# A change to a kernel

A Trainium2 kernel in raw Bass. Each change is traced through the code before it is run; then its result is given, and at the end why.

## The inputs

From the reference program:

~~~python
D_MODEL = 1024
BATCH = 1
SEQ = 512
DEPTH = 2
DEC_BATCH = 8
DEC_SEQ = 4
PAST_LEN = 4096
PAGE_SIZE = 128
ML_HEADS = 4
ML_DK = 64
ML_DV = 64
ML_W = ML_HEADS * ML_DV
GD_HEADS = 4
GD_DK = 128
GD_DV = 128
GD_KW = GD_HEADS * GD_DK
GD_VW = GD_HEADS * GD_DV
GD_CONV = 4
GD_CONV_CH = 2 * GD_KW + GD_VW
HG_HEADS = 4
HG_DK = 64
HG_DV = 64
HG_W = HG_HEADS * HG_DV
MIX_W = ML_W + GD_VW + HG_W
D_FF = -(-8 * D_MODEL // (3 * 256)) * 256
CHUNK = 64
EPS = 1e-6
NEG = -1e30
IN_SIZES = (ML_HEADS * ML_DK, ML_HEADS * ML_DK, ML_W, ML_W, ML_HEADS, ML_HEADS,
            GD_KW, GD_KW, GD_VW, GD_VW, GD_HEADS, GD_HEADS,
            HG_HEADS * HG_DK, HG_HEADS * HG_DK, HG_W, HG_W)
IN_WIDTH = sum(IN_SIZES)
kernel_name = 'hymba_style_mlstm_gdn_hgrn2_step'
_drawn_inputs = setup_inputs
def setup_inputs(seed: int = 0) -> dict:
    key = jax.random.key(seed)
    ks = jax.random.split(key, 24)
    f32 = jnp.float32
    def nrm(k, shape, scale):
        return jax.random.normal(k, shape, f32) * scale
    dt = jnp.exp(jax.random.uniform(ks[14], (DEPTH, GD_HEADS), f32, math.log(1e-3), math.log(0.1)))
    return {
        'x_prompt': nrm(ks[0], (BATCH, SEQ, D_MODEL), 1.0),
        'x_sample': nrm(ks[1], (DEC_BATCH, DEC_SEQ, D_MODEL), 1.0),
        'state_mlstm_C': nrm(ks[2], (DEPTH, DEC_BATCH, ML_HEADS, ML_DK, ML_DV), 0.1),
        'state_mlstm_n': jnp.abs(nrm(ks[3], (DEPTH, DEC_BATCH, ML_HEADS, ML_DK), 0.1)),
        'state_mlstm_m': nrm(ks[4], (DEPTH, DEC_BATCH, ML_HEADS), 0.5),
        'state_gdn_S': nrm(ks[5], (DEPTH, DEC_BATCH, GD_HEADS, GD_DK, GD_DV), 0.1),
        'state_gdn_conv': nrm(ks[6], (DEPTH, DEC_BATCH, GD_CONV - 1, GD_CONV_CH), 1.0),
        'state_hgrn_S': nrm(ks[7], (DEPTH, DEC_BATCH, HG_HEADS, HG_DK, HG_DV), 0.3),
        'norm1_w': 1.0 + nrm(ks[8], (DEPTH, D_MODEL), 0.02),
        'w_in': nrm(ks[9], (DEPTH, D_MODEL, IN_WIDTH), D_MODEL ** -0.5),
        'ml_i_bias': nrm(ks[10], (DEPTH, ML_HEADS), 0.1),
        'ml_f_bias': 3.0 + 3.0 * jax.random.uniform(ks[11], (DEPTH, ML_HEADS), f32),
        'ml_norm_w': 1.0 + nrm(ks[12], (DEPTH, ML_DV), 0.02),
        'gd_conv_w': nrm(ks[13], (DEPTH, GD_CONV, GD_CONV_CH), GD_CONV ** -0.5),
        'gd_A_log': jnp.log(jax.random.uniform(ks[15], (DEPTH, GD_HEADS), f32, 1.0, 16.0)),
        'gd_dt_bias': dt + jnp.log(-jnp.expm1(-dt)),
        'gd_norm_w': 1.0 + nrm(ks[16], (DEPTH, GD_DV), 0.02),
        'hg_lower_bounds': nrm(ks[17], (DEPTH, HG_HEADS * HG_DK), 0.1),
        'hg_norm_w': 1.0 + nrm(ks[18], (DEPTH, HG_DV), 0.02),
        'w_out': nrm(ks[19], (DEPTH, MIX_W, D_MODEL), MIX_W ** -0.5),
        'norm2_w': 1.0 + nrm(ks[20], (DEPTH, D_MODEL), 0.02),
        'w_gate_up': nrm(ks[21], (DEPTH, D_MODEL, 2 * D_FF), D_MODEL ** -0.5),
        'w_down': nrm(ks[22], (DEPTH, D_FF, D_MODEL), D_FF ** -0.5),
        'final_norm_w': 1.0 + nrm(ks[23], (D_MODEL,), 0.02),
    }
def setup_inputs(seed=0):
    import zlib
    import numpy as np
    out = dict(_drawn_inputs(seed))
    spreads = {}
    factors = {'ml_norm_w': 13.414,
     'gd_norm_w': 12.957,
     'hg_norm_w': 7.52,
     'norm2_w': 2.942,
     'final_norm_w': 8.462}
    for name, (base, spread) in spreads.items():
        noise = np.random.default_rng([zlib.crc32(name.encode()), seed]).standard_normal(out[name].shape)
        drawn = base * np.exp(spread * noise) if base else spread * noise
        out[name] = __import__('jax').numpy.asarray(drawn.astype(out[name].dtype))
    for name, factor in factors.items():
        out[name] = (out[name] * factor).astype(out[name].dtype)
    return out
~~~

## The kernel

This version passes the check below. Parts that the changes do not touch are left out, as marked.

~~~python
from contextlib import ExitStack, contextmanager
import numpy as np
import concourse.bass as bass
from concourse import mybir
F32 = mybir.dt.float32
F32R = mybir.dt.float32r
U32 = mybir.dt.uint32
ALU = mybir.AluOpType
ACT = mybir.ActivationFunctionType
AX = mybir.AxisListType
P = 128
D, SEQ, DEPTH, NSEQ, DSEQ = 1024, 512, 2, 8, 4
SAMP = NSEQ * DSEQ
TOK = SEQ + SAMP
HALF = TOK // 2
NT = SEQ // P + 1
H = 4
DKM, DKG, DKH = 64, 128, 64
CONV = 4
GT = 3 * H * DKG // P
KT = D // P
FF = 2816
FT = FF // P
MIX = H * (DKM + DKG + DKH)
EPS = 1e-6
# ... lines 26 to 29 left out
GROUP = 520
# ... lines 31 to 33 left out
LI, LF, GG, BETA = 0, 4, 8, 12
ARENA = 21240
SLOTS = 11
# ... lines 37 to 73 left out
    sig = Signals(nc)
# ... lines 75 to 83 left out
class Memory:
    def __init__(self, nc, stack, const_at, n_const):
# ... lines 86 to 91 left out
        self.bank = [stack.enter_context(nc.psum_tensor(f"bank{i}", [P, 512], F32)) for i in range(8)]
# ... lines 93 to 96 left out
        self.hT = self.take(KT, TOK)
# ... lines 98 to 110 left out
        self.silu = self.take(4, HALF)
# ... lines 112 to 115 left out
        self.colw = self.take(64)
# ... lines 117 to 150 left out
    def c(self, name, rows=P):
        at, n = self.const_at[name]
        return self.const[0:rows, at:at + n]
# ... lines 154 to 157 left out
def setup_phase(nc, m, d):
# ... lines 159 to 163 left out
    with phase(nc) as (sig, block):
# ... lines 165 to 218 left out
        def _(act):
            nc.scalar.preload_act_table_set(EXP_LN)
            act.wait_ge(sig["bounds_shifted"], DEPTH)
            act.activation(pr, m.lb, ACT.Exp).then_inc(sig["bounds_exp"], 1)
# ... lines 223 to 230 left out
def three_passes(pe, out, wH, wL, hH, hL, first, last):
    pe.matmul(out, wH, hH, start=first, stop=False)
    pe.matmul(out, wH, hL, start=False, stop=False)
    return pe.matmul(out, wL, hH, start=False, stop=last)
def rows_of(w, one, k, cols):
    return w[one, k * P:(k + 1) * P, cols].rearrange("o p n -> (o p) n")
class Slabs:
    def __init__(self, sig, raw, high, low):
        self.sig, self.raw, self.highs, self.lows = sig, raw, high, low
        self.slots = raw.shape[1]
    def all_free(self, pe):
        for s in range(self.slots):
            pe.sem_inc(self.sig[f"slot{s}_used"], 1)
    def all_split(self, dve):
        for s in range(self.slots):
            dve.sem_inc(self.sig[f"slot{s}_split"], 1)
# ... lines 247 to 252 left out
    def high(self, act, s, n, width=512, freed=None):
        act.wait_ge(self.sig[f"slot{s}_loaded"], 16 * n + 16)
        act.wait_ge(*(freed or (self.sig[f"slot{s}_used"], n + 1)))
        act.copy(self.highs[:, s, 0:width], self.raw[:, s, 0:width]).then_inc(self.sig[f"slot{s}_high"], 1)
    def low(self, dve, s, n, width=512):
        dve.wait_ge(self.sig[f"slot{s}_high"], n + 1)
        dve.tensor_tensor(self.lows[:, s, 0:width], self.raw[:, s, 0:width],
                          self.highs[:, s, 0:width].bitcast(F32), ALU.subtract
                          ).then_inc(self.sig[f"slot{s}_split"], 1)
    def wait(self, pe, s, n):
        pe.wait_ge(self.sig[f"slot{s}_split"], n + 2)
    def used(self, s):
        return self.sig[f"slot{s}_used"]
HALF_OF = (slice(0, HALF), slice(HALF, TOK))
def norm_square(act, m, sig, k, sq):
    act.activation(sq, m.x[:, k], ACT.Square).then_inc(sig["squares"], 1)
def norm_sum(dve, m, sig, k, sq):
    if k < KT:
        dve.wait_ge(sig["squares"], k + 1)
        if k > 3:
            dve.wait_ge(sig["square_sum"], k - 3)
        total, more = sq[k % 2], sq[k]
    else:
        dve.wait_ge(sig["square_sum"], KT - 2)
        total, more = sq[0], sq[1]
    dve.tensor_tensor(total, total, more, ALU.add).then_inc(sig["square_sum"], 1)
def norm_total(pe, m, sig, total):
    pe.wait_ge(sig["square_sum"], KT - 1)
    for half in range(2):
        pe.matmul(m.bank[half][:, 0:HALF], m.c("ones"), total[:, HALF_OF[half]], start=True, stop=True
                  ).then_inc(sig["total"], 1)
def norm_rstd(act, m, sig, rstd):
    for half in range(2):
        act.wait_ge(sig["total"], half + 1)
        act.activation(rstd[:, HALF_OF[half]], m.bank[half][:, 0:HALF], ACT.Ln, scale=1.0 / D, bias=EPS
                       ).then_inc(sig["rstd_ln"], 1)
    act.wait_ge(sig["rstd_ln"], 2)
    act.activation(rstd, rstd, ACT.Exp, scale=-0.5).then_inc(sig["rstd"], 1)
class Moving:
    def __init__(self, sig, made, high, low):
        self.sig, self.made, self.highs, self.lows = sig, made, high, low
    def high(self, act, k, wait=True):
        if wait:
            act.wait_ge(self.sig["h_made"], k + 1)
        act.copy(self.highs[:, k], self.made[:, k]).then_inc(self.sig["h_high"], 1)
    def low(self, dve, k, base=0):
        dve.wait_ge(self.sig["h_high"], base + k + 1)
        dve.tensor_tensor(self.lows[:, k], self.made[:, k], self.highs[:, k].bitcast(F32), ALU.subtract
                          ).then_inc(self.sig["h_split"], 1)
def norm_apply(dve, m, sig, h, w, rstd, behind, base=0):
    dve.wait_ge(sig["rstd"], 1)
    for k in range(KT + 1):
        if k < KT:
            dve.scalar_tensor_tensor(out=h.made[:, k], in0=m.x[:, k], scalar=w[:, k:k + 1], in1=rstd,
                                     op0=ALU.mult, op1=ALU.mult).then_inc(sig["h_made"], 1)
        if k > 0:
            h.low(dve, k - 1, base)
            behind(k - 1)
def feature_group(pe, m, sig, slabs, h, n, g, h_base=None):
    for k in range(KT):
        slabs.wait(pe, k, n)
        if h_base is not None:
            pe.wait_ge(sig["h_split"], h_base + k + 1)
        for b in range(8):
            t, half = b // 2, b % 2
            if k == 0:
                pe.wait_ge(sig["first_banks_read" if b < 4 else "last_banks_read"], 4 * g + b % 4 + 1)
            tile = slice(t * P, (t + 1) * P)
            mm = three_passes(pe, m.bank[b][:, 0:HALF], slabs.highs[:, k, tile], slabs.lows[:, k, tile],
                              h.highs[:, k, HALF_OF[half]], h.lows[:, k, HALF_OF[half]], k == 0, k == KT - 1)
            if k == KT - 1:
                mm.then_inc(sig["bank_done"], 1)
            elif b == 7:
                mm.then_inc(slabs.used(k), 1)
def input_phase(nc, m, d, l):
# ... lines 328 to 335 left out
    rstd = m.take(TOK)
    assert m.top <= m.hT_at + KT * TOK
    m.top = keep
    sq = [m.mlF[:, k] for k in range(4)] + [m.hgF[:, k] for k in range(4)]
    made = m.view(m.tokp_at, KT, TOK)
# ... lines 341 to 358 left out
    with parts, phase(nc) as (sig, block):
        def tensor(shape, dtype):
            return parts.enter_context(m.tensor(shape, dtype))
        slabs = Slabs(sig, tensor([KT, GROUP], F32), tensor([KT, GROUP], F32R), tensor([KT, GROUP], F32R))
# ... lines 363 to 386 left out
        def _(pe):
# ... lines 388 to 396 left out
            pe.wait_ge(sig["rstd_ln"], 2)
# ... lines 398 to 402 left out
            for u, (kind, what) in enumerate(units, FIRST):
                pe.wait_ge(sig["first_banks_read" if u % 4 < 2 else "last_banks_read"],
                           2 * (u // 4 * 2 + u % 2) + 2)
                if kind == "norm":
                    for half in range(2):
                        pe.wait_ge(sig["norm_squares"], 2 * what + half + 1)
                        pe.matmul(m.bank[2 * (u % 4) + half][:, :], m.c("ones"), norm_sq[half], start=True, stop=True
                                  ).then_inc(sig["bank_done"], 1)
# ... lines 411 to 414 left out
                for k in range(KT):
                    if i == 0:
                        slabs.wait(pe, k, NF + n)
                    for half in range(2):
# ... lines 419 to 423 left out
                        if k == KT - 1:
                            mm.then_inc(sig["bank_done"], 1)
                        elif i == NT - 1 and half == 1:
                            mm.then_inc(slabs.used(k), 1)
        def evacuate(eng, copy, mine):
            read = sig[("first_banks_read", "last_banks_read")[mine]]
            def features(g, prompt, sample):
                for t in (2 * mine, 2 * mine + 1):
                    eng.wait_ge(sig["bank_done"], 8 * g + 2 * t + 1)
                    copy(prompt(t)[:, 0:HALF], m.bank[2 * t][:, 0:HALF]).then_inc(read, 1)
                    eng.wait_ge(sig["bank_done"], 8 * g + 2 * t + 2)
                    copy(prompt(t)[:, HALF:SEQ], m.bank[2 * t + 1][:, 0:SEQ - HALF])
                    copy(sample(t), m.bank[2 * t + 1][:, SEQ - HALF:HALF]).then_inc(read, 1)
# ... lines 437 to 441 left out
            def unit(u, i, place, w2):
# ... lines 443 to 445 left out
                for half in range(2):
                    eng.wait_ge(sig["bank_done"], 2 * u + half + 1)
# ... lines 448 to 493 left out
        def _(act):
            def convolve(t):
                b = t % 2
                act.wait_ge(sig[f"conv{b}"], t // 2 * 4 + 4)
                act.activation(m.gdF[:, t, CONV - 1:], acc[b], ACT.Silu).then_inc(sig[f"conv{b}_stored"], 1)
            def norm(u, a):
                for half in range(2) if a >= 0 else ():
                    act.wait_ge(sig["bank_done"], 2 * u + half + 1)
                    act.activation(norm_sq[half], m.bank[2 * (u % 4) + half][:, :], ACT.Ln, bias=EPS
                                   ).then_inc(sig["first_banks_read"], 1)
                for half in range(2) if a >= 0 else ():
                    act.wait_ge(sig["first_banks_read"], 2 * (u // 4 * 2) + 4 + half + 1)
                    act.activation(norm_sq[half], norm_sq[half], ACT.Exp, scale=-0.5).then_inc(sig["inverse_norm"], 1)
                squares(a + 1)
            def activations(n, i):
                if (n, i) == (0, 2):
                    act.wait_ge(sig["first_banks_read"], 4 + 4 * NF)
                    act.wait_ge(sig["last_banks_read"], 4 + 4 * NF)
                    act.activation(m.hgF[:, 0:2, :], m.hgF[:, 0:2, :], ACT.Silu)
                    act.activation(m.hgF[:, 2:4, :], m.hgF[:, 2:4, :], ACT.Sigmoid)
                elif i == 1 and n > 0:
                    act.wait_ge(sig["first_banks_read"], banks_read(False, n - 1))
                    act.wait_ge(sig["last_banks_read"], banks_read(True, n - 1))
                    if n == 1:
                        x = m.tokp[:, :, 1, 0:H * DKG]
                        act.activation(x, x, ACT.Silu).then_inc(sig["gates_silu"], 1)
# ... lines 520 to 530 left out
            def high(k, n, freed=None, width=512):
                slabs.high(act, k, n, width, freed)
            act.sem_inc(sig["first_banks_read"], 4)
# ... lines 534 to 539 left out
            for k in range(KT):
                h.high(act, k)
                if k + 2 < KT:
                    slabs.high(act, k + 2, 0)
            deltanet, others = stream(act, high, act.copy, 0, convolve, norm, activations)
# ... lines 545 to 548 left out
            act.activation(m.gdC.rearrange("p t n -> p (t n)"), sacc.rearrange("p t b n -> p (t b n)"), ACT.Silu)
        @block.vector
        def _(dve):
# ... lines 552 to 574 left out
            def low(k, n, freed=None, width=512):
                slabs.low(dve, k, n, width)
            slabs.all_split(dve)
            dve.wait_ge(sig["rows_turned"], 1)
            dve.tensor_copy(m.colw, m.bank[7][:, 0:64]).then_inc(sig["colw_ready"], 1)
            for k in range(2, KT + 1):
                norm_sum(dve, m, sig, k, sq)
# ... lines 582 to 586 left out
            dve.sem_inc(sig["last_banks_read"], 4)
            slabs.low(dve, 0, 0)
            slabs.low(dve, 1, 0)
            dve.wait_ge(sig["colw_ready"], 1)
            norm_apply(dve, m, sig, h, m.colw[:, 48:56], rstd, lambda k: slabs.low(dve, k + 2, 0) if k + 2 < KT else None)
            deltanet, others = stream(dve, low, copy, 1, convolve, norm, lambda n, i: None)
            deltanet()
            dve.wait_ge(sig["first_banks_read"], 16)
            dve.wait_ge(sig["last_banks_read"], 16)
# ... lines 596 to 598 left out
        def _(pool):
            pool.memset(m.gdF[:, :, 0:CONV - 1], 0.0).then_inc(sig["window_empty"], 1)
            pool.wait_ge(sig["first_banks_read"], 16)
            pool.wait_ge(sig["last_banks_read"], 16)
# ... lines 603 to 623 left out
def prep_phase(nc, m, d, l):
    one = bass.ds(l, 1)
# ... lines 626 to 631 left out
    with phase(nc) as (sig, block):
# ... lines 633 to 647 left out
        def _(pool):
            pool.tensor_copy(m.lbl, m.lb[:, bass.ds(l * 2, 2)])
# ... lines 650 to 688 left out
        def _(act):
            g2 = m.tokp[:, :, 2, OG2:OG2 + H * DKH]
            act.activation(g2, g2, ACT.Silu).then_inc(sig["gates_silu"], 1)
            act.activation(m.gates[:, :, BETA:BETA + 4], m.tokp[:, :, 1, B1:B1 + 4], ACT.Sigmoid)
            nc.scalar.preload_act_table_set(EXP_LN)
            act.activation(rows["negA"], rows["negA"], ACT.Exp).then_inc(sig["decay_rates"], 1)
            act.wait_ge(sig["fy_abs"], 1)
            act.activation(ab, ab, ACT.Exp, scale=-1.0).then_inc(sig["fy_ln"], 1)
            act.wait_ge(sig["fy_ln"], 1)
            act.activation(ab, ab, ACT.Ln, bias=1.0).then_inc(sig["fy_ln"], 1)
# ... lines 699 to 705 left out
def load_states(sp, m, d, l, st, sig):
    one = bass.ds(l, 1)
# ... lines 708 to 714 left out
    for h in range(H):
        half, pair = slice(64 * (h % 2), 64 * (h % 2) + 64), h // 2
# ... lines 717 to 721 left out
def store_states(sp, m, d, l, st, who, last_m, sig):
    one = bass.ds(l, 1)
    for h in range(H):
        odd = h % 2
        half, pair = slice(64 * odd, 64 * odd + 64), h // 2
        seqs = slice(odd, odd + 1) if who == "p" else slice(0, NSEQ)
# ... lines 728 to 737 left out
HALVES = tuple((odd, slice(64 * odd, 64 * odd + 64)) for odd in range(2))
def chunk_phase(nc, m, st, nseq, c, d=None, l=None, prompt=None):
# ... lines 740 to 746 left out
    same = m.c("same_s" if sample else "ones", T)[:, 0:T]
    endsel = m.c("end_s", T)
    ident = m.c("ident", T)[:, 0:T]
    ones = m.c("ones")
    rows = layer_rows(m)
    def low(lv):
        return m.c(f"low{lv}", T)[:, 0:T]
# ... lines 754 to 809 left out
    if sample:
# ... lines 811 to 814 left out
        hTc = m.hT[:, :, SEQ:]
    else:
        gt = lambda a, z: m.gdF[:, a:z, bass.ds(c * P + (CONV - 1), P)]
        mlF = lambda a, z: m.mlF[:, a:z, bass.ds(c * P, P)]
        hgF = lambda a, z: m.hgF[:, a:z, bass.ds(c * P, P)]
        tk = lambda g, a, z: m.tokp[:, bass.ds(c, 1), g, a:z].rearrange("p o n -> p (o n)")
        gates_src = m.gates[:, bass.ds(c, 1), :].rearrange("p o n -> p (o n)")
        hTc = m.hT[:, :, bass.ds(c * P, P)]
# ... lines 823 to 825 left out
    pair_of = lambda h: (slice(64 * (h % 2), 64 * (h % 2) + 64), h // 2)
# ... lines 827 to 831 left out
    with phase(nc) as (sig, block):
# ... lines 833 to 839 left out
        def _(act):
            def rstd(ms, n, ready, name):
                act.wait_ge(sig[ready], H)
                act.activation(ms, ms, ACT.Ln, scale=1.0 / n, bias=EPS).then_inc(sig[name], 1)
                act.wait_ge(sig[name], 1)
                act.activation(ms, ms, ACT.Exp, scale=-0.5).then_inc(sig[name], 1)
            def head_squares(sq, src, ms, name):
                for h in range(H):
                    act.activation(sq[:, h], src[:, h], ACT.Square, accum_out=ms[:, h:h + 1]
                                   ).then_inc(sig[name + "_ms"], 1)
            def norm(i):
                b, sq = ((G0, sqk), (G1, sqq))[i]
                act.wait_ge(sig["norm_sums"], i + 1)
                act.activation(flat(sq), b[:, 0:W], ACT.Ln, bias=EPS).then_inc(sig["norm_ln"], 1)
                act.wait_ge(sig["norm_ln"], i + 1)
                act.activation(flat(sq), flat(sq), ACT.Exp, scale=-0.5).then_inc(sig["norm_ready"], 1)
# ... lines 856 to 862 left out
            act.activation(hlf, hlf, ACT.Ln).then_inc(sig["logf"], 1)
# ... lines 864 to 866 left out
            act.activation(EA[0:T], EA[0:T], ACT.Exp, scale=-1.0).then_inc(sig["gd_EA"], 1)
            act.wait_ge(sig["gd_Dmin"], 1)
            act.activation(EB[0:T], EB[0:T], ACT.Exp).then_inc(sig["gd_EB"], 1)
            if sample:
                norm(1)
            act.activation(flat(edb), G2[:, 0:W], ACT.Exp).then_inc(sig["gd_edb"], 1)
            act.wait_ge(sig["gd_dd"], 1)
            act.activation(kfac[0:T], ddc[0:T], ACT.Exp).then_inc(sig["gd_kfac"], 1)
# ... lines 875 to 891 left out
            def hg_decays():
                act.wait_ge(sig["lev"], 2 * nl)
                act.activation(lev, lev, ACT.Exp).then_inc(sig["lev_ready"], 1)
                act.wait_ge(sig["hg_dl"], 1)
                act.activation(bH, bH, ACT.Exp).then_inc(sig["hg_eb"], 1)
                act.activation(hkd, hkd, ACT.Exp, scale=-1.0).then_inc(sig["hg_ekd"], 1)
                act.mul(vS, gt(8, 12), -1.0).then_inc(sig["v_taken"], 1)
            def decayed_keys():
                act.wait_ge(sig["k_turned"], 1)
                act.wait_ge(sig["gd_kfac"], 1)
                for h in range(H):
                    act.activation(kdec[0:T, h], G3[0:T, h * DKG:(h + 1) * DKG], ACT.Copy, scale=kfac[0:T, h:h + 1]
                                   ).then_inc(sig["gd_kdec"], 1)
            def ml_weights():
                act.wait_ge(sig["ml_D"], 2)
                act.activation(mW[0:T], mW[0:T], ACT.Exp, scale=-1.0).then_inc(sig["ml_E"], 1)
                act.wait_ge(sig["ml_wD"], 1)
                act.activation(wexp, wexp, ACT.Exp, scale=-1.0).then_inc(sig["ml_wexp"], 1)
# ... lines 910 to 915 left out
            if sample:
# ... lines 917 to 921 left out
                for b in range(nseq):
                    act.activation(hx[0:T, :, b], heads(tk(2, I2, I2 + H * DKH)), ACT.Copy, scale=seqrow[:, b:b + 1])
                    act.activation(vx[0:T, :, b], vext[0:T], ACT.Copy, scale=seqrow[:, b:b + 1]
# ... lines 925 to 928 left out
            act.activation(kw[0:T], kw[0:T], ACT.Exp).then_inc(sig["ml_kw"], 1)
            act.wait_ge(sig["ml_mt"], 1)
            act.activation(emt[0:T], mcol[0:T, :], ACT.Exp, scale=-1.0).then_inc(sig["ml_emt"], 1)
            act.wait_ge(sig["gd_u"], 1)
            act.copy(flat(u[0:T]), G1[0:T, :]).then_inc(sig["u_ready"], 1)
            if sample:
                for b in range(nseq):
                    act.activation(ux[0:T, b], G1[0:T, :], ACT.Copy, scale=seqrow[:, b:b + 1]
# ... lines 937 to 941 left out
            rstd(mms[0:T], DKM, "ml_ms", "ml_rstd")
            act.wait_ge(sig["gd_o"], 1)
            head_squares(heads(og[0:T, :]), heads(G2[0:T, :]), msg[0:T], "gd")
            rstd(msg[0:T], DKG, "gd_ms", "gd_rstd")
            act.wait_ge(sig["hg_o"], 1)
            head_squares(heads(hog[0:T, :]), heads(H0[0:T, 0:H * DKH]), hms[0:T], "hg")
            rstd(hms[0:T], DKH, "hg_ms", "hg_rstd")
# ... lines 949 to 951 left out
        def _(pool):
            def mul(out, a, b):
                return pool.tensor_tensor(out, a, b, ALU.mult)
            def blocks(lv):
# ... lines 956 to 958 left out
                mul(AM[lv % 2][0:T], A[0:T], over_heads(low(lv))).then_inc(sig["AM_ready"], 1)
# ... lines 960 to 1010 left out
        def _(dve):
# ... lines 1012 to 1054 left out
            else:
                for j in range(2):
                    dve.tensor_tensor_scan(bH[:, j], ones[:, 0:T], hlf[:, j], 0.0, ALU.mult, ALU.add
# ... lines 1058 to 1064 left out
            mul(Dg[0:T], A[0:T], over_heads(low(0))).then_inc(sig["gd_A0"], 1)
# ... lines 1066 to 1294 left out
        def _(pe):
# ... lines 1296 to 1313 left out
            pe.matmul(M1[:, 8:12], ones[0:T, :], lf, start=True, stop=True)
# ... lines 1315 to 1317 left out
            if sample:
                pe.wait_ge(sig["squares"], 1)
                pe.matmul(G0[:, 0:W], ones, flat(sqk), start=True, stop=True).then_inc(sig["norm_sums"], 1)
            pe.wait_ge(sig["gd_ug"], 1)
            pe.matmul(G2[:, 0:W], ones[0:T, :], flat(ug[0:T]), start=True, stop=True).then_inc(sig["gd_drows"], 1)
            if sample:
                pe.wait_ge(sig["squares"], 2)
                pe.matmul(G1[:, 0:W], ones, flat(sqq), start=True, stop=True).then_inc(sig["norm_sums"], 1)
# ... lines 1326 to 1328 left out
            pe.matmul(M0[:, 0:W], ones[0:T, :], flat(ua[0:T]), start=True, stop=True).then_inc(sig["ml_arows"], 1)
# ... lines 1330 to 1535 left out
def recurrence_phase(nc, m, d, l):
    T, W = P, H * P
    rows = layer_rows(m)
    ident, ones, upto, never = m.c("ident"), m.c("ones"), m.c("upto"), m.c("never")
# ... lines 1540 to 1558 left out
    def products(bank):
# ... lines 1560 to 1582 left out
    mog, sq = m.take(H * DKM), m.take(H * DKG)
# ... lines 1584 to 1590 left out
    S, C, Sh, mp = m.S_gd, m.C_ml, m.S_hg, m.m_ml
# ... lines 1592 to 1594 left out
    at = lambda c: slice(c * P, (c + 1) * P)
    gd = lambda a, c: m.gdF[:, a:a + 4, CONV - 1 + c * P:CONV - 1 + (c + 1) * P]
    tok = lambda g, c, a, n: m.tokp[:, c, g, a:a + n]
    pair_of = lambda h: (slice(64 * (h % 2), 64 * (h % 2) + 64), h // 2)
    PER = {"p1": 6, "p1_masked": 6, "p2": 6, "turned": 5, "Y": 5, "X": 7, "An": 4, "kdec": 4, "bv": 4, "r": 4,
           "scores": LEVELS, "hacc": LEVELS + 1, "att": 2, "wexp": 4, "lk": LEVELS - 1, "lq": LEVELS, "bH": 2, "D": LEVELS, "lev": 2,
           "ekd": 2, "hqp": 2, "mqp": 2, "M": 4, "mW": 2, "den": 3, "h": 4, "S": 4, "C": 4, "Sh": 4,
           "ml_ms": 4, "gd_ms": 4, "hg_ms": 4, "mix": 12, "mix_turned": 2, "mix_taken": 2, "vext": 2}
    with phase(nc) as (sig, block):
# ... lines 1604 to 1607 left out
        def _(pe):
# ... lines 1609 to 1773 left out
            pe.matmul(B7[:, 32:64], ones, sums, start=True, stop=True)
            for odd, half in HALVES:
                mm = pe.matmul(B7[half, 64:65], rows["mlw"][0:1], ones[0:1, 0:1], start=True, stop=True)
# ... lines 1777 to 1841 left out
        def _(act):
            def decays(c):
                act.wait_ge(*done("EAm", c))
                act.activation(A, A, ACT.Exp, scale=-1.0).then_inc(sig["EA"], 1)
                act.wait_ge(*done("EBm", c))
                x = att[c % 2]
                act.activation(x, x, ACT.Exp).then_inc(sig["EB"], 1)
# ... lines 1849 to 1851 left out
                act.activation(flat(edb), B2, ACT.Exp).then_inc(sig["edb"], 1)
# ... lines 1853 to 1871 left out
            def hg_log(c):
# ... lines 1873 to 1875 left out
                act.activation(hlf, f[:, :, at(c)], ACT.Ln).then_inc(sig["logf"], 1)
# ... lines 1877 to 1887 left out
            def hg_decays(c):
                act.wait_ge(*done("D", c))
                act.activation(lev[:, 0, 1:], lev[:, 0, 1:], ACT.Exp, scale=-1.0).then_inc(sig["lev"], 1)
                act.activation(lev[:, 1], lev[:, 1], ACT.Exp).then_inc(sig["lev"], 1)
                if c > 1:
                    act.wait_ge(*done("hk_turned", c - 2))
                for j in range(2):
                    act.activation(hkd[c % 2][:, j], bH[:, j], ACT.Exp, scale=-1.0, bias=bH[:, j, T - 1:T]
                                   ).then_inc(sig["ekd"], 1)
                act.wait_ge(*done("ekd", c))
                act.activation(bH, bH, ACT.Exp).then_inc(sig["eb"], 1)
# ... lines 1899 to 1902 left out
            def decayed_keys(c):
# ... lines 1904 to 1906 left out
                for h in range(H):
                    act.activation(kdec[c % 2][:, h], B2[:, h * DKG:(h + 1) * DKG], ACT.Copy, scale=kfac[:, c, h:h + 1]
                                   ).then_inc(sig["kdec"], 1)
            def weighted_values(c):
# ... lines 1911 to 1913 left out
                for h in range(H):
                    act.activation(bv[c % 2][:, h], B2[:, h * DKG:(h + 1) * DKG], ACT.Copy,
                                   scale=m.gates[:, c, BETA + h:BETA + h + 1]).then_inc(sig["bv"], 1)
            def ml_weights(c):
                act.wait_ge(*done("mW", c))
                act.activation(mW, mW, ACT.Exp).then_inc(sig["E"], 1)
# ... lines 1920 to 1922 left out
                for h in range(H):
                    half, j = pair_of(h)
                    act.activation(wexp[half, j], M[half, h], ACT.Exp, scale=-1.0, bias=mp[half, h]
                                   ).then_inc(sig["wexp"], 1)
            def ml_columns(c):
                act.wait_ge(*done("kwD", c))
                act.activation(kw, kw, ACT.Exp).then_inc(sig["kw"], 1)
                act.wait_ge(*done("mt", c))
                act.activation(emt, mcol, ACT.Exp, scale=-1.0).then_inc(sig["emt"], 1)
            def head_squares(src, at0, n, name, base=0):
                for h in range(H):
                    act.activation(sq[:, base + h * n:base + (h + 1) * n], src(h), ACT.Square, scale=n ** -0.5,
# ... lines 1935 to 1942 left out
            def hg_squares(c):
# ... lines 1944 to 1948 left out
                act.activation(ms, ms, ACT.Ln, bias=EPS).then_inc(sig["ms_ln"], 1)
                act.wait_ge(*done("ms_ln", c))
                act.activation(ms, ms, ACT.Exp, scale=-0.5).then_inc(sig["rstd"], 1)
            def outputs(c):
                act.wait_ge(*done("rstd", c))
                if c > 0:
                    act.wait_ge(*done("mix_turned", c - 1))
                for h in range(H):
                    act.activation(mix[:, h * DKM:(h + 1) * DKM], mog[:, h * DKM:(h + 1) * DKM], ACT.Copy,
                                   scale=ms[:, h:h + 1]).then_inc(sig["mix"], 1)
                for first, n, k, name in ((H * DKM, DKG, 4, "gd_gated"), (H * (DKM + DKG), DKH, 8, "hg_gated")):
                    act.wait_ge(*done(name, c))
                    for h in range(H):
                        x = mix[:, first + h * n:first + (h + 1) * n]
                        act.activation(x, x, ACT.Copy, scale=ms[:, k + h:k + h + 1]).then_inc(sig["mix"], 1)
# ... lines 1964 to 1968 left out
            def mix_out(c):
                act.wait_ge(*done("mix_turned", c, 1))
                act.copy(m.hT[:, 2:6, at(c)], B4.rearrange("p (k t) -> p k t", k=4)).then_inc(sig["mix_taken"], 1)
                act.wait_ge(*done("mix_turned", c, 2))
                turned = B7.rearrange("p (k t) -> p k t", k=4)
                act.activation(m.hT[:, 0:2, at(c)], turned[:, 0:2], ACT.Copy, scale=mlwc)
                act.copy(m.hT[:, 6:8, at(c)], turned[:, 2:4]).then_inc(sig["mix_taken"], 1)
            hg_queries(0)
            hg_log(0)
            act.activation(m.mlF[:, 2:4, 0:SEQ], m.mlF[:, 2:4, 0:SEQ], ACT.Copy, scale=DKM ** -0.5
                           ).then_inc(sig["mk"], 1)
            act.wait_ge(sig["dd"], 1)
            act.activation(kfac, kfac, ACT.Exp).then_inc(sig["kfac"], 1)
            act.activation(ed, cols[:, 0, :, 4:8], ACT.Exp).then_inc(sig["ed"], 1)
            act.activation(edl, cols[:, 1, :, 4:8], ACT.Exp).then_inc(sig["edl"], 1)
# ... lines 1984 to 2047 left out
        def _(dve):
# ... lines 2049 to 2070 left out
            def hg_sums(c):
# ... lines 2072 to 2075 left out
                for j in range(2):
                    dve.tensor_tensor_scan(bH[:, j], ones, hlf[:, j], 0.0, ALU.mult, ALU.add).then_inc(sig["bH"], 1)
            def inverse_start(c):
                dve.wait_ge(*done("kqk", c))
                dve.wait_ge(*done("EA", c))
                for h in range(H):
                    dve.scalar_tensor_tensor(out=A[:, h], in0=products((B0, B1)[h // 2])[1][:, h % 2], scalar=nbeta[:, c, h:h + 1],
# ... lines 2083 to 2087 left out
                for k, bank in enumerate((B0, B1)):
                    x = att[c % 2][:, 2 * k:2 * k + 2]
                    mul(x, products(bank)[0], x).then_inc(sig["att"], 1)
            def hg_differences(c):
# ... lines 2092 to 2095 left out
                tt(lev[:, 1, 0], v[:, :, 1], v[:, :, 0], ALU.subtract).then_inc(sig["D"], 1)
                for lv in range(1, LEVELS):
# ... lines 2098 to 2100 left out
                    tt(out, v, bc(v[:, :, 0:1, n - 1:n], P, P // n, 2, n), ALU.subtract).then_inc(sig["D"], 1)
# ... lines 2102 to 2131 left out
            def hg_operands(c, lv):
# ... lines 2133 to 2135 left out
                elif c > 0:
# ... lines 2137 to 2325 left out
                    hg_state(b)
                if now:
                    hg_place(c, 5)
                    hg_decayed(c)
                    hg_place(c, 6)
                if old:
                    hg_gated(b)
def output_phase(nc, m, d, l, st):
    one = bass.ds(l, 1)
    OUT, UP = D // 512, FF // 256
    DOWN0 = OUT + UP
    silu, rstd = m.silu, m.rstd2
    spare = silu.rearrange("p (k x) n -> p k (x n)", k=2)
    sq = [m.act[:, FT - 6 + k] for k in range(6)] + [spare[:, 0], spare[:, 1]]
    def slot_fill(e):
        return e % SLOTS, (DOWN0 if e % SLOTS < KT else 0) + e // SLOTS
    def spent(sig, e):
        if e % FT == FT - 1:
            return sig["bank_done"], 8 * (DOWN0 + e // FT + 1)
        s = e % SLOTS
        told = len([x for x in range(s, e + 1, SLOTS) if x % FT != FT - 1])
        return sig[f"slot{s}_used"], (DOWN0 if s < KT - 1 else 0) + 1 + told
    def freed(sig, e):
        if e >= SLOTS:
            return spent(sig, e - SLOTS)
        return (sig["bank_done"], 8 * DOWN0) if e == KT - 1 else None
    parts = ExitStack()
    with parts, phase(nc) as (sig, block):
        def tensor(shape, dtype):
            return parts.enter_context(m.tensor(shape, dtype))
        slabs = Slabs(sig, m.down_slab, tensor([SLOTS, 512], F32R), tensor([SLOTS, 512], F32R))
        h = Moving(sig, m.hT, tensor([KT, TOK], F32R), tensor([KT, TOK], F32R))
        first = (tensor([TOK], F32R), tensor([TOK], F32R))
        def act_parts(k):
            return (first[0][:, :], first[1][:, :]) if k == 0 else (h.highs[:, k % KT], h.lows[:, k % KT])
        @block.sync
        def _(sp):
            with sp.Fori(0, OUT) as j:
                for k in range(KT):
                    slabs.load(sp, k, j, rows_of(d["w_out"], one, k, bass.ds(j * 512, 512)))
            store_states(sp, m, d, l, st, "s", m.mcol_s[DSEQ - 1:SAMP:DSEQ, :], sig)
            w = d["w_gate_up"].rearrange("l p (g n) -> l p g n", g=2)
            with sp.Fori(0, UP) as j:
                for k in range(KT):
                    slabs.load(sp, k, OUT + j, w[one, k * P:(k + 1) * P, :, bass.ds(j * 256, 256)]
                               .rearrange("o p g n -> (o p) g n"))
            with sp.Fori(0, 2) as j:
                for k in range(FT):
# ... lines 2374 to 2388 stand in the diff
                for k in range(FT):
                    s, n = slot_fill(k)
                    slabs.wait(pe, s, n + 2 * j)
                    pe.wait_ge(sig["act_split"], FT * j + k + 1)
                    for b in range(8):
                        t, half = b // 2, b % 2
                        if k == 0:
                            pe.wait_ge(sig["first_banks_read" if b < 4 else "last_banks_read"],
                                       4 * j + 4 * DOWN0 + b % 4 + 1)
                        tile = slice(t * P, (t + 1) * P)
                        high, low = (x[:, HALF_OF[half]] for x in act_parts(k))
                        mm = three_passes(pe, m.bank[b][:, 0:HALF], slabs.highs[:, s, tile], slabs.lows[:, s, tile],
                                          high, low, k == 0, k == FT - 1)
                        if k == FT - 1:
                            mm.then_inc(sig["bank_done"], 1)
                        elif b == 7:
                            mm.then_inc(slabs.used(s), 1)
        def down(split, tile, evac):
            for e in range(2 * FT):
                if e + 6 < 2 * FT:
                    split(e + 6)
                if e % FT == FT - 1:
                    evac(DOWN0 + e // FT)
                if e + 2 < 2 * FT:
                    tile(e + 2)
        @block.scalar
        def _(act):
            def high(k, n):
                first = isinstance(n, int) and n == 0
                slabs.high(act, k, n, freed=(sig["bank_done"], 8 * n) if k == KT - 1 and not first else None)
            def high_down(e):
# ... lines 2420 to 2436 stand in the diff
                high(k, 0)
                if k + 3 < KT:
# ... lines 2439 to 2459 stand in the diff
                gates(g)
                for k in (6, 7):
                    high(k, g + 1)
            for e in range(6):
                high_down(e)
            tile(0)
            gates(DOWN0 - 1)
            tile(1)
            down(high_down, tile, lambda g: None)
        @block.vector
        def _(dve):
            def low(s, n):
                slabs.low(dve, s, n)
            def low_down(e):
                slabs.low(dve, *slot_fill(e))
            def tile(e):
                dve.wait_ge(sig["act_high"], e + 1)
                high, low = act_parts(e % FT)
                dve.tensor_tensor(low, m.act[:, e % FT], high.bitcast(F32), ALU.subtract
                                  ).then_inc(sig["act_split"], 1)
            def add(g, j):
                for b in range(8):
                    dve.wait_ge(sig["bank_done"], 8 * g + b + 1)
# ... lines 2483 to 2495 stand in the diff
            for k in range(3):
                h.low(dve, k)
            for k in range(KT):
                low(k, 0)
                if k + 3 < KT:
                    h.low(dve, k + 3)
            for k in range(6):
                low(k, 1)
# ... lines 2504 to 2527 stand in the diff
def final_phase(nc, m, d):
    m.top = m.arena
    wrows = m.take(P)
    y = m.take(NT, D)
    sq, rstd = m.take(KT, TOK), m.take(TOK)
    with phase(nc) as (sig, block):
        @block.sync
        def _(sp):
            sp.dma_start(wrows[0:KT, :], d["final_norm_w"].rearrange("(k p) -> k p", p=P)
                         ).then_inc(sig["rows_loaded"], 16)
            for i in range(NT):
                sp.wait_ge(sig["y_even"], i + 1)
                sp.wait_ge(sig["y_odd"], i + 1)
                dst = d["y_prompt"][0, i * P:(i + 1) * P, :] if i < NT - 1 else \
                    d["y_sample"].rearrange("b t n -> (b t) n")
                sp.dma_start(dst, y[0:tile_rows(i), i, :]).then_inc(sig["y_stored"], 16)
            sp.wait_ge(sig["y_stored"], 16 * NT)
        @block.tensor
        def _(pe):
            pe.wait_ge(sig["rows_loaded"], 16)
            pe.transpose(m.bank[7][:, 0:KT], wrows[0:KT, :], m.c("ident", KT)[:, 0:KT]).then_inc(sig["rows_turned"], 1)
            norm_total(pe, m, sig, sq[:, 0])
            pe.wait_ge(sig["h_made"], KT)
            for u in range(2 * NT):
                i, g = u // 2, u % 2
                n = tile_rows(i)
                if u >= 6:
                    pe.wait_ge(sig["y_even" if g == 0 else "y_odd"], (u - 6) // 2 + 1)
                for k in range(4):
                    mm = pe.transpose(m.bank[u % 6][0:n, k * P:(k + 1) * P], m.hT[:, 4 * g + k, i * P:i * P + n],
                                      m.c("ident"))
                mm.then_inc(sig["y_turned"], 1)
        def evacuate(eng, copy, g):
            for i in range(NT):
                n = tile_rows(i)
                u = 2 * i + g
                eng.wait_ge(sig["y_turned"], u + 1)
                copy(y[0:n, i, g * 512:(g + 1) * 512], m.bank[u % 6][0:n, :]
                     ).then_inc(sig["y_even" if g == 0 else "y_odd"], 1)
        @block.scalar
        def _(act):
            for k in range(KT):
                norm_square(act, m, sig, k, sq[:, k])
            norm_rstd(act, m, sig, rstd)
            evacuate(act, act.copy, 0)
        @block.vector
        def _(dve):
            dve.wait_ge(sig["rows_turned"], 1)
            dve.tensor_copy(m.colw[:, 0:KT], m.bank[7][:, 0:KT]).then_inc(sig["colw_ready"], 1)
            for k in range(2, KT + 1):
                norm_sum(dve, m, sig, k, [sq[:, k] for k in range(KT)])
            dve.wait_ge(sig["colw_ready"], 1)
            dve.wait_ge(sig["rstd"], 1)
            for k in range(KT):
                dve.scalar_tensor_tensor(out=m.hT[:, k], in0=m.x[:, k], scalar=m.colw[:, k:k + 1], in1=rstd,
                                         op0=ALU.mult, op1=ALU.mult).then_inc(sig["h_made"], 1)
# ... lines 2584 to 2609 left out
_OUTS = [("y_prompt", (1, SEQ, D)), ("y_sample", (NSEQ, DSEQ, D))] + _states("p", 1) + _states("s", NSEQ)
# ... lines 2611 to 2625 left out
~~~

## The check

Each version is built for the chip and then run in the instruction-level simulator with its race detector on. The run must end, and the outputs must be finite and agree with the reference within bounds. A version can fail by a data race, a semaphore race, a deadlock, NaN or inf, wrong values, a read of memory that it has not written, or a refusal by the build. The simulator fills memory that was never written with NaN and refuses most reads of bytes that still belong to an earlier tile.

## Change 1, to the kernel above

~~~diff
--- before.py
+++ after.py
@@ -2374,15 +2374,42 @@
                     s, n = slot_fill(k)
                     slabs.load(sp, s, n + 2 * j, rows_of(d["w_down"], one, k, bass.ds(j * 512, 512)))
             sp.wait_ge(sig["state_stored"], STORES)
+        def first_gate_group(pe):
+            EARLY, SPARE = 4, (6, 7)
+            def part(k, banks):
+                for b in banks:
+                    t, half = b // 2, b % 2
+                    if k == 0:
+                        pe.wait_ge(sig["first_banks_read" if b < 4 else "last_banks_read"], 4 * OUT + b % 4 + 1)
+                    tile = slice(t * P, (t + 1) * P)
+                    mm = three_passes(pe, m.bank[b][:, 0:HALF], slabs.highs[:, k, tile], slabs.lows[:, k, tile],
+                                      h.highs[:, k, HALF_OF[half]], h.lows[:, k, HALF_OF[half]], k == 0, k == KT - 1)
+                    if k == KT - 1:
+                        mm.then_inc(sig["bank_done"], 1)
+                    elif b == 7:
+                        mm.then_inc(slabs.used(k), 1)
+            for k in range(EARLY):
+                slabs.wait(pe, k, OUT)
+                pe.wait_ge(sig["h_split"], KT + k + 1)
+                part(k, range(6))
+            pe.wait_ge(sig["square_sum"], KT - 1)
+            for half in range(2):
+                pe.wait_ge(sig["last_banks_read"], 4 * OUT + SPARE[half] % 4 + 1)
+                pe.matmul(m.bank[SPARE[half]][:, 0:HALF], m.c("ones"), sq[0][:, HALF_OF[half]], start=True, stop=True
+                          ).then_inc(sig["total"], 1)
+            pe.wait_ge(sig["rstd_ln"], 2)
+            for k in range(EARLY):
+                part(k, SPARE)
+            for k in range(EARLY, KT):
+                slabs.wait(pe, k, OUT)
+                pe.wait_ge(sig["h_split"], KT + k + 1)
+                part(k, range(8))
         @block.tensor
         def _(pe):
             slabs.all_free(pe)
             feature_group(pe, m, sig, slabs, h, 0, 0, h_base=0)
             feature_group(pe, m, sig, slabs, h, 1, 1)
-            pe.wait_ge(sig["first_banks_read"], 4 + 4 * OUT)
-            norm_total(pe, m, sig, sq[0])
-            pe.wait_ge(sig["rstd_ln"], 2)
-            feature_group(pe, m, sig, slabs, h, OUT, OUT, h_base=KT)
+            first_gate_group(pe)
             with pe.Fori(OUT + 1, DOWN0) as g:
                 feature_group(pe, m, sig, slabs, h, g, g)
             with pe.Fori(0, 2) as j:
@@ -2420,17 +2447,16 @@
                 slabs.high(act, *slot_fill(e), freed=freed(sig, e))
             def tile(e):
                 if e == 0:
-                    act.wait_ge(sig["last_banks_read"], 4 + 4 * (OUT + 1))
+                    act.wait_ge(sig["products"], 4)
                 elif e <= FT:
-                    act.wait_ge(sig["last_banks_read"], 4 + 4 * DOWN0)
+                    act.wait_ge(sig["products"], 4 * UP)
                 if e >= KT:
                     act.wait_ge(*spent(sig, e - 2))
                 act.copy(act_parts(e % FT)[0], m.act[:, e % FT]).then_inc(sig["act_high"], 1)
             def gates(g):
                 for b in range(4):
-                    act.wait_ge(sig["bank_done"], 8 * g + b + 1)
-                    act.wait_ge(sig["last_banks_read"], 4 * g + b + 1)
-                    act.activation(silu[:, b, :], m.bank[b][:, 0:HALF], ACT.Silu).then_inc(sig["first_banks_read"], 1)
+                    act.wait_ge(sig["gate_scaled"], 4 * (g - OUT) + b + 1)
+                    act.activation(silu[:, b, :], silu[:, b, :], ACT.Silu).then_inc(sig["gate_silu"], 1)
             for k in range(3):
                 h.high(act, k, wait=False)
             for k in range(KT):
@@ -2439,21 +2465,31 @@
                     h.high(act, k + 3, wait=False)
             for k in range(KT):
                 high(k, 1)
+            def moving(k):
+                if k < KT - 1:
+                    act.wait_ge(slabs.used(k), 1 + OUT)
+                else:
+                    act.wait_ge(sig["bank_done"], 8 * OUT)
+                h.high(act, k)
             for k in range(6):
                 high(k, 2)
-                if k >= 2:
-                    t = k - 2
+                if k < 4:
+                    moving(k)
+                    t = k
                     act.wait_ge(sig["first_banks_read" if t < 2 else "last_banks_read"], 4 + 2 * (t % 2) + 2)
                     norm_square(act, m, sig, t, sq[t])
-            for t in range(4):
-                act.wait_ge(sig["first_banks_read" if t < 2 else "last_banks_read"], 8 + 2 * (t % 2) + 2)
-                norm_square(act, m, sig, 4 + t, sq[4 + t])
+            for t in range(4, KT):
+                moving(t)
+                norm_square(act, m, sig, t, sq[t])
             nc.scalar.preload_act_table_set(EXP_LN)
-            norm_rstd(act, m, sig, rstd)
-            for k in range(KT):
-                h.high(act, k)
-                if k < 2:
-                    high(6 + k, 2)
+            for half in range(2):
+                act.wait_ge(sig["total"], half + 1)
+                act.activation(rstd[:, HALF_OF[half]], m.bank[6 + half][:, 0:HALF], ACT.Ln, scale=1.0 / D, bias=EPS
+                               ).then_inc(sig["rstd_ln"], 1)
+            act.wait_ge(sig["rstd_ln"], 2)
+            act.activation(rstd, rstd, ACT.Exp, scale=-0.5).then_inc(sig["rstd"], 1)
+            for k in (6, 7):
+                high(k, 2)
             with act.Fori(OUT, DOWN0 - 1) as g:
                 for k in range(6):
                     high(k, g + 1)
@@ -2483,13 +2519,27 @@
                     x = m.x[:, 4 * j + b // 2, HALF_OF[b % 2]]
                     dve.tensor_tensor(x, x, m.bank[b][:, 0:HALF], ALU.add
                                       ).then_inc(sig["first_banks_read" if b < 4 else "last_banks_read"], 1)
+            def made(k):
+                dve.tensor_scalar(m.hT[:, k], m.x[:, k], m.colw[:, 56 + k:57 + k], None, ALU.mult
+                                  ).then_inc(sig["h_made"], 1)
+            def scaled(g):
+                for b in range(4):
+                    dve.wait_ge(sig["bank_done"], 8 * g + b + 1)
+                    dve.wait_ge(sig["last_banks_read"], 4 * g + b + 1)
+                    dve.tensor_tensor(silu[:, b, :], m.bank[b][:, 0:HALF], rstd[:, HALF_OF[b % 2]], ALU.mult
+                                      ).then_inc(sig["gate_scaled"], 1)
+                    dve.sem_inc(sig["first_banks_read"], 1)
+                for b in range(4):
+                    dve.wait_ge(sig["bank_done"], 8 * g + 4 + b + 1)
+                    out = m.act[:, bass.ds(2 * (g - OUT) + b // 2, 1), HALF_OF[b % 2]]
+                    dve.tensor_tensor(out.rearrange("p o n -> p (o n)"), m.bank[4 + b][:, 0:HALF], rstd[:, HALF_OF[b % 2]],
+                                      ALU.mult).then_inc(sig["last_banks_read"], 1)
             def product(g):
                 for b in range(4):
-                    dve.wait_ge(sig["bank_done"], 8 * g + 4 + b + 1)
-                    dve.wait_ge(sig["first_banks_read"], 4 * g + b + 5)
-                    out = m.act[:, bass.ds(2 * (g - OUT) + b // 2, 1), HALF_OF[b % 2]]
-                    dve.tensor_tensor(out.rearrange("p o n -> p (o n)"), silu[:, b, :], m.bank[4 + b][:, 0:HALF],
-                                      ALU.mult).then_inc(sig["last_banks_read"], 1)
+                    dve.wait_ge(sig["gate_silu"], 4 * (g - OUT) + b + 1)
+                    dve.wait_ge(sig["last_banks_read"], 4 * g + b + 5)
+                    x = m.act[:, bass.ds(2 * (g - OUT) + b // 2, 1), HALF_OF[b % 2]].rearrange("p o n -> p (o n)")
+                    dve.tensor_tensor(x, silu[:, b, :], x, ALU.mult).then_inc(sig["products"], 1)
             slabs.all_split(dve)
             dve.sem_inc(sig["first_banks_read"], 4)
             dve.sem_inc(sig["last_banks_read"], 4)
@@ -2504,24 +2554,39 @@
             add(0, 0)
             for k in (6, 7):
                 low(k, 1)
+            dve.wait_ge(sig["first_banks_read"], 8)
+            dve.wait_ge(sig["last_banks_read"], 8)
+            for k in range(4):
+                made(k)
             for k in range(6):
                 low(k, 2)
+                if k < 4:
+                    h.low(dve, k, KT)
                 if k >= 4:
                     norm_sum(dve, m, sig, k - 2, sq)
             add(1, 1)
+            for k in range(4, KT):
+                dve.wait_ge(sig["first_banks_read" if k < 6 else "last_banks_read"], 8 + 2 * (k % 2) + 2)
+                made(k)
+            for k in range(4, KT):
+                h.low(dve, k, KT)
             for t in range(4, KT + 1):
                 norm_sum(dve, m, sig, t, sq)
-            norm_apply(dve, m, sig, h, m.colw[:, 56:64], rstd, lambda k: low(6 + k, 2) if k < 2 else None, KT)
+            for k in (6, 7):
+                low(k, 2)
+            dve.wait_ge(sig["rstd"], 1)
             dve.wait_ge(sig["state_stored"], STORES)
             with dve.Fori(OUT, DOWN0 - 1) as g:
                 for k in range(6):
                     low(k, g + 1)
-                product(g)
+                scaled(g)
                 for k in (6, 7):
                     low(k, g + 1)
+                product(g)
             for e in range(6):
                 low_down(e)
             tile(0)
+            scaled(DOWN0 - 1)
             product(DOWN0 - 1)
             tile(1)
             down(low_down, tile, lambda g: add(g, g - DOWN0))
~~~

### Trace

1. Hunks in order.
 - PE: `first_gate_group` replaces the norm total and group OUT=2. It accumulates k 0..3 in banks 0..5, puts the norm sum in banks 6 and 7, then does banks 6,7 for k 0..3, then k 4..7 on all banks.
 - ACT `tile`: waits on `products` (4, then 4*UP=44). `gates`: waits on `gate_scaled`, applies Silu to `silu` in place, increments `gate_silu`; it no longer reads PSUM or increments `first_banks_read`.
 - ACT prologue: `moving(k)` writes `h.highs` early; squares 4..7 drop their own bank waits; the Ln reads banks 6 and 7; `high(6,2)` and `high(7,2)` come after rstd.
 - DVE: `made`, `scaled` and a new `product`. `scaled` reads banks 0..3 into `silu` and banks 4..7 into `m.act`, times `rstd`; `product` multiplies in SBUF.
 - DVE schedule: `made`, `h.low(…, KT)`, `norm_sum`, `low`, then `scaled(g)`, `low` 6 and 7, `product(g)`.

2. PE counts. OUT=2, UP=11, DOWN0=13. `first_banks_read` starts at 4 and gains 4 in each of add(0) and add(1), reaching 12. `part(0, …)` waits 9..12 for banks 0..3 and 9,10 on `last_banks_read` for banks 4,5. The spare waits are 11 and 12, met by the reads of banks 6 and 7 in add(1). The ones matmul starts and stops in bank 6 or 7; PE then waits `rstd_ln` 2, so both Ln reads end before `part(0, SPARE)` restarts those banks with `start` true. Each used(k), k<7, gets one increment through b==7, and bank_done gets eight at k==7. The open groups in banks 0..5 are other banks, so the has_written clearing does not reach them.

3. Does `moving(k)` overwrite `h.highs[k]` under group 1? used(k) is 1 from `all_free`, 2 after group 0, 3 after group 1; the wait is `1 + OUT` = 3. For k=7 it is bank_done 16. `h.low(dve, k, KT)` waits h_high 8+k+1, after that ACT copy, so the lows are free too. Closed.

4. `made(k)` writes `m.hT[:, k]`. Its earlier readers are the first-pass `h.high` and `h.low`; each first-pass DVE `h.low` waited on `h_high`. For k 0..3 both counters must be 8, which add(0) gives. For k=4,5 the waits are 10,12 on the first counter, and for k=6,7 10,12 on the last. The squares of tiles 4..7 lost their waits on x; `moving(t)` waits h_made t+1, which follows those DVE waits, so x[t] is complete.

5. Is there a cycle in the prologue? ACT `high(0,2)` needs used(0)=3; PE group 1 needs only slabs n=1, all split before DVE's `made`. DVE `low(k,2)`, `h.low(k,KT)` and norm_sum 2 and 3 use ACT work k 0..3, which waits only on PE group 1 and add(0). add(1) then runs, `made` 4..7, ACT `moving` 4..7 and squares, and norm_sum 4..8, ending at square_sum 7 = KT-1. PE gets its norm sum, ACT makes rstd, and only then `high(6,2)`, needed by PE at k=6. PE reaches `rstd_ln` after the sum. No cycle.

6. Loop, g=2. DVE: low 0..5 for n=3 needs used(k) at 4, from PE group 2. `scaled(2)` waits bank_done 17..20 and 21..24. ACT `gates(2)` waits gate_scaled 1..4, then `high(6,3)`; DVE low 6 and 7 follow; `product(2)` waits gate_silu 1..4 and last_banks_read 13..16, exactly what `scaled(2)` leaves. A middle trip, g=7: gate_scaled 21..24 and last_banks_read 33..36 agree. At g=12: gate_scaled 41..44, products end at 44, and `tile(1)` waits 44. `tile(0)` needs 4 products, which cover `m.act[:, 0]`.

7. Memory. `silu` also holds sq[6] and sq[7], read by DVE norm sums before `scaled(2)`. sq[0] is m.act[16]; PE's read precedes rstd, hence every `scaled`. In `scaled(g+1)` the write to `silu` follows `product(g)` on DVE, and that product waited for ACT. Each PSUM-reading tensor_tensor has one PSUM and one SBUF input, so it is legal under the one-PSUM-input rule.

8. Values: x*w is multiplied through the weights, and each token column is scaled by `rstd[:, HALF_OF[b % 2]]` on both gate and up before the Silu and product. Same algebra.

9. How are banks 0..3 released? The lines are
 `dve.tensor_tensor(silu[:, b, :], m.bank[b][:, 0:HALF], …).then_inc(sig["gate_scaled"], 1)` and `dve.sem_inc(sig["first_banks_read"], 1)`.
 The completion increment goes to `gate_scaled`; the release that PE waits on is a separate instruction after it. Does that show that the read has ended? The Trainium skill's PSUM page says that semaphore ops are sequencer instructions and the sequencer only waits for earlier ones to be dispatched; an increment behind an engine instruction is not a completion signal. So `first_banks_read` can go from 12 to 13 while DVE is still reading bank 0.

10. Does another wait order it? PE's group 3, bank 0, k=0 waits `first_banks_read` 4*3+0+1 = 13, the first `sem_inc` of `scaled(2)`, and slot0's split for n=3, made by `low(0, 3)`, issued before `scaled(2)`. PE waits on neither `gate_scaled` nor `gate_silu`. Bank 4's wait, tied to a later DVE completion, comes after PE has already issued the bank 0 write. The same holds into the down group: act_split 1 comes from `tile(0)`, before `scaled(12)`. The matmul with `start` true on bank 0 is therefore unordered with DVE's read.

11. Is `sem_inc` used so elsewhere in printed lines? `all_free`, `all_split` and the opening increments of 4 release nothing that is in flight. In `evacuate`, one copy without an increment is covered by the next copy's `then_inc`, an engine completion on the same engine; `sem_inc` is not that. Banks 4..7 are safe, since their release is `then_inc(sig["last_banks_read"], 1)` on the read itself.

12. Weighing: counts, schedule, operands and algebra hold. The one fault is the release of banks 0..3 by `sem_inc`, first met when group 3 restarts bank 0. In time PE usually has seven other banks to finish first, so values may well be right, but no edge orders the two accesses. The residual doubt is whether the simulator lets `sem_inc` count as after the preceding DVE instruction. The forecast is a data race on a PSUM bank between DVE's read and PE's next write.

Verdict before the run: it fails with a data race (chance of passing: 33 in 100).

### Result

The version failed with a data race.

~~~text
PsumBankConflict: PSUM bank conflict (core 0): PE WRITE(bank0) and the earlier DVE READ(bank0) both use PSUM bank 0, partitions 0-31, and nothing orders them: the earlier instruction is DVE instruction #782 and engine PE is only synchronized with DVE instructions through #776.
Prior Instruction I-8892 : DVE TensorTensor wait:S[last_banks_read]>=R[DVE_tmp_8889] out=[dt.float32@sbuf_set+28328:[[31960, 128], [1, 272]]] in=[dt.float32@bank0_set:[[512, 128], [1, 272]], dt.float32@sbuf_set+29416:[[31960, 128], [1, 272]]] op=AluOpType.mult  update:S[gate_scaled]++1
Current Instruction I-7406 :  PE Matmult wait:S[first_banks_read]>=R[PE_tmp_7403] out=[dt.float32@bank0_set:[[512, 128], [1, 272]]] in=[dt.float32r@arena10_set:[[4352, 128], [1, 272]], dt.float32r@arena8_set:[[5632, 128], [1, 128]]] start_tensor_calc=True stop_tensor_calc=False tile_size=(128, 128) tile_position=(0, 0) 
~~~

## Trying a fix

Steps 9 and 10 found this: DVE #782 is the `scaled` read of bank 0, updating only `gate_scaled`, while PE waits on `first_banks_read` and is synchronized only through #776. The read itself can carry that release; ACT can wait on the same counter.

~~~diff
--- before.py
+++ after.py
@@ -2456,5 +2456,5 @@
             def gates(g):
                 for b in range(4):
-                    act.wait_ge(sig["gate_scaled"], 4 * (g - OUT) + b + 1)
+                    act.wait_ge(sig["first_banks_read"], 4 * g + b + 5)
                     act.activation(silu[:, b, :], silu[:, b, :], ACT.Silu).then_inc(sig["gate_silu"], 1)
             for k in range(3):
@@ -2528,6 +2528,5 @@
                     dve.wait_ge(sig["last_banks_read"], 4 * g + b + 1)
                     dve.tensor_tensor(silu[:, b, :], m.bank[b][:, 0:HALF], rstd[:, HALF_OF[b % 2]], ALU.mult
-                                      ).then_inc(sig["gate_scaled"], 1)
-                    dve.sem_inc(sig["first_banks_read"], 1)
+                                      ).then_inc(sig["first_banks_read"], 1)
                 for b in range(4):
                     dve.wait_ge(sig["bank_done"], 8 * g + 4 + b + 1)
~~~

Each release now follows the completed read, so PE's restart of banks 0..3 is ordered. The counter stands at 12 before `scaled(2)`, whose reads make 13 to 16, exactly ACT's `4 * g + b + 5`; at g=12 they make 53 to 56, which also fit the down group's waits. All increments stay on DVE. A fault hidden behind the first, in the new prologue or the in-place products, is the remaining risk. Chance of passing: 86 in 100.

The patched version failed with a data race.

~~~text
RaceCondition: Single-core race (core 0)
WRITE(sbuf) without proper synchronization with prior op READ(sbuf) which is DVE instruction #792, but this WRITE is only synchronized with DVE instructions through #791.
Prior Instruction I-8974 : DVE TensorTensor wait:S[last_banks_read]>=R[DVE_tmp_8971] out=[dt.float32@sbuf_set:R[DVE_tmp_8926][[31960, 128], [1, 272]]] in=[dt.float32@sbuf_set+28328:[[31960, 128], [1, 272]], dt.float32@sbuf_set:R[DVE_tmp_8926][[31960, 128], [1, 272]]] op=AluOpType.mult  update:S[products]++1
Current Instruction I-8890 : DVE TensorTensor wait:S[last_banks_read]>=R[DVE_tmp_8887] out=[dt.float32@sbuf_set+28328:[[31960, 128], [1, 272]]] in=[dt.float32@bank0_set:[[512, 128], [1, 272]], dt.float32@sbuf_set+29416:[[31960, 128], [1, 272]]] op=AluOpType.mult  update:S[first_banks_read]++1
~~~

### A second try, on top of the first

The PSUM conflict is gone: the first cause and its patch were right, but the next trip of the loop now shows a fault that it hid. DVE #792 is `product(g)` for b=0, reading `silu[:, 0, :]` at +28328. The current DVE instruction is `scaled` of the next trip, writing the same bytes, with DVE synchronized only through #791. Its wait, `last_banks_read` 4*g+b+1, counts only earlier bank reads, and `gate_silu` shows only that ACT has finished. Step 7 took program order on DVE as enough; the change's `scaled` brought this reuse of `silu`. DVE must wait for the completed products. The same hazard holds for all four b. A wait for 4*(g-OUT)+4 at the end of `product` covers them without a count below one at g=2.

~~~diff
--- before.py
+++ after.py
@@ -2540,4 +2540,5 @@
                     x = m.act[:, bass.ds(2 * (g - OUT) + b // 2, 1), HALF_OF[b % 2]].rearrange("p o n -> p (o n)")
                     dve.tensor_tensor(x, silu[:, b, :], x, ALU.mult).then_inc(sig["products"], 1)
+                dve.wait_ge(sig["products"], 4 * (g - OUT) + 4)
             slabs.all_split(dve)
             dve.sem_inc(sig["first_banks_read"], 4)
~~~

The counts are 4 at g=2, 8 at g=3 and 44 at g=12, each reached by products already issued, so no deadlock is added. Every later `scaled` then follows the reads of `silu`. Before g=2, the norm sums' reads of `silu` are ordered through `total` and `rstd`. The products' own `m.act` inputs already wait on `last_banks_read`. The remaining risk is another fault in the down group, which the run has not reached. Chance of passing: 86 in 100.

The patched version passed the check.

The run confirms that both orders satisfy the check; the patched version was not run on a chip. The patch cures both faults. It gives up an overlap: the wait for all four products also holds back the next trip's `low` calls, and it follows the last trip, where `silu` is not reused. "The remaining risk is another fault in the down group" is too narrow: later gate groups were unreached too. The first try's list of risks, "the new prologue or the in-place products", was also too narrow: it did not name the next trip's rewrite of `silu` by `scaled`.

## Why change 1 failed

The deciding rule is that of the Trainium skill's PSUM page: the sequencer waits for earlier instructions to be dispatched, not to complete. Before the change ACT's Silu itself read banks 0..3 and carried `.then_inc(sig["first_banks_read"], 1)`.

The second rule: in this check, order on DVE's queue does not by itself allow a DVE write over bytes that an earlier DVE instruction reads. A wait, directly or through other waits, or an explicit drain must show that the read has completed. Before the change ACT's `gates(g)` waited `last_banks_read` `4 * g + b + 1`, and from the second gate group on that count was made by `product(g - 1)`, which read both `silu` and the bank. The change carried the wait into `scaled`, but moved the `silu` read's increment to `products`, so the old count no longer covers it.

A run on the chip would be harmed if the PSUM accesses overlap: the page gives `PSUM_COLLISION`, status 1004 and wrong data. Harm on a chip from the `silu` reuse is not shown by these runs.

The trace in hindsight. The forecast was right, by the right cause: steps 9 and 10 decided it.

Step 5 is false twice in its "only". "PE group 1 needs only slabs n=1": it also waits 5 to 8 on both bank-read semaphores, from `add(0, 0)`. ACT work k 0..3 "waits only on PE group 1 and add(0)": `moving` also waits `h_made` k+1, from DVE's `made`. The same step gives `low(k,2)` ACT work k 0..3, but `low(4,2)` and `low(5,2)` need ACT's `high(4,2)` and `high(5,2)`, which wait on PE group 1. None of these makes a cycle.

Step 7 closed `silu` reuse by DVE order and by `product`'s wait for ACT; the second run refutes that, and the patched version's `products` wait supplies the order. So "The one fault" in step 12 is false as well: there were two. That step's doubt, whether `sem_inc` counts as ordered after the DVE read, is settled for the simulator: it does not.

To carry over. When a change moves a PSUM read to another engine or semaphore, check that the count the next matmul waits on shows the read completed. The reading instruction can carry the increment, or the increment can follow a wait that covers the read's completion; a `sem_inc` merely issued after the read is not enough. Check too that each wait kept from before still covers the completion of the last read of the buffer to be rewritten, even on the same engine.
